# Splitting the twelve q/k projection weights ahead of time during the first FFN, staged through DRAM for the mixing phase

A Trainium2 kernel in Tile, reviewed for correctness before it was run.

## The reference

~~~python
import jax, jax.numpy as jnp
from jax import lax
import numpy as np
D_MODEL = 1024
BATCH = 1
SEQ = 1024
DEPTH = 1
N_META = 16
BLOCK = 128
HEAD_DIM = 64
ROPE_THETA = 10000.0
EPS = 1e-6
NEG_INF = -1e30
SA_HEADS = 8
SA_KV_HEADS = 1
TOPK_MAX = 256
IDX_HEADS = 4
IDX_DIM = 64
SW_HEADS = 8
SW_KV_HEADS = 2
WINDOW = 128
D_FF = 2816
IN_SIZES = (
    SA_HEADS * HEAD_DIM,
    SA_KV_HEADS * HEAD_DIM,
    SA_KV_HEADS * HEAD_DIM,
    IDX_HEADS * IDX_DIM,
    IDX_DIM,
    IDX_HEADS,
    SW_HEADS * HEAD_DIM,
    SW_KV_HEADS * HEAD_DIM,
    SW_KV_HEADS * HEAD_DIM,
    D_MODEL,
    D_MODEL,
)
IN_WIDTH = int(sum(IN_SIZES))
IN_SPLITS = tuple(int(v) for v in np.cumsum(IN_SIZES)[:-1])
kernel_name = "hybrid_dsa_swa_sink_macaron_meta"
def rmsnorm(x, g):
    xf = x.astype(jnp.float32)
    y = xf * lax.rsqrt(jnp.mean(xf * xf, axis=-1, keepdims=True) + EPS)
    return (y * g.astype(jnp.float32)).astype(x.dtype)
def rope(x, pos):
    d = x.shape[-1]
    inv_freq = 1.0 / (ROPE_THETA ** (jnp.arange(0, d, 2, dtype=jnp.float32) / d))
    ang = pos.astype(jnp.float32)[:, None] * inv_freq[None, :]
    cos = jnp.cos(ang)[None, :, None, :].astype(x.dtype)
    sin = jnp.sin(ang)[None, :, None, :].astype(x.dtype)
    x1, x2 = x[..., : d // 2], x[..., d // 2:]
    return jnp.concatenate([x1 * cos - x2 * sin, x2 * cos + x1 * sin], axis=-1)
def swiglu(x, w_gate, w_up, w_down):
    return (jax.nn.silu(x @ w_gate) * (x @ w_up)) @ w_down
def sparse_branch(qa, ka, va, qi, ki, wi, pos, kvalid, topk):
    B, N = qa.shape[0], qa.shape[1]
    NC = N // BLOCK
    scale = HEAD_DIM ** -0.5
    def to_blocks(t):
        return jnp.moveaxis(t.reshape((B, NC, BLOCK) + t.shape[2:]), 1, 0)
    def one_block(args):
        qa_b, qi_b, wi_b, qpos = args
        rel = jax.nn.relu(jnp.einsum('bqhd,bsd->bqhs', qi_b, ki).astype(jnp.float32))
        score = jnp.einsum('bqhs,bqh->bqs', rel, wi_b.astype(jnp.float32))
        admissible = kvalid[None, :] & (pos[None, :] <= qpos[:, None])
        score = jnp.where(admissible[None], score, NEG_INF)
        top_val, top_idx = lax.top_k(score, topk)
        sel_ok = top_val > 0.5 * NEG_INF
        k_sel = jax.vmap(lambda a, i: a[i])(ka, top_idx)
        v_sel = jax.vmap(lambda a, i: a[i])(va, top_idx)
        s = jnp.einsum('bqhd,bqkd->bqhk', qa_b, k_sel).astype(jnp.float32) * scale
        s = jnp.where(sel_ok[:, :, None, :], s, NEG_INF)
        p = jax.nn.softmax(s, axis=-1).astype(va.dtype)
        o = jnp.einsum('bqhk,bqkd->bqhd', p, v_sel)
        return o.reshape(B, BLOCK, SA_HEADS * HEAD_DIM)
    out = lax.map(one_block, (to_blocks(qa), to_blocks(qi), to_blocks(wi), pos.reshape(NC, BLOCK)))
    return jnp.moveaxis(out, 0, 1).reshape(B, N, SA_HEADS * HEAD_DIM)
def swa_branch(qs, ks, vs, sinks, pos, kvalid):
    B, N = qs.shape[0], qs.shape[1]
    NC = N // BLOCK
    G = SW_HEADS // SW_KV_HEADS
    scale = HEAD_DIM ** -0.5
    q = qs.reshape(B, NC, BLOCK, SW_KV_HEADS, G, HEAD_DIM)
    k = ks.reshape(B, NC, BLOCK, SW_KV_HEADS, HEAD_DIM)
    v = vs.reshape(B, NC, BLOCK, SW_KV_HEADS, HEAD_DIM)
    shift = lambda t: jnp.concatenate([jnp.zeros_like(t[:, :1]), t[:, :-1]], axis=1)
    kb = jnp.concatenate([shift(k), k], axis=2)
    vb = jnp.concatenate([shift(v), v], axis=2)
    pos_c = pos.reshape(NC, BLOCK)
    val_c = kvalid.reshape(NC, BLOCK)
    prev_pos = jnp.concatenate([jnp.full((1, BLOCK), -1, pos.dtype), pos_c[:-1]], axis=0)
    prev_val = jnp.concatenate([jnp.zeros((1, BLOCK), bool), val_c[:-1]], axis=0)
    kpos = jnp.concatenate([prev_pos, pos_c], axis=1)
    kval = jnp.concatenate([prev_val, val_c], axis=1)
    diff = pos_c[:, :, None] - kpos[:, None, :]
    mask = kval[:, None, :] & (diff >= 0) & (diff < WINDOW)
    s = jnp.einsum('bcqkgd,bcskd->bckgqs', q, kb).astype(jnp.float32) * scale
    s = jnp.where(mask[None, :, None, None], s, NEG_INF)
    sink = sinks.astype(jnp.float32).reshape(1, 1, SW_KV_HEADS, G, 1, 1)
    m = jnp.maximum(jnp.max(s, axis=-1, keepdims=True), sink)
    e = jnp.exp(s - m)
    p = e / (jnp.sum(e, axis=-1, keepdims=True) + jnp.exp(sink - m))
    o = jnp.einsum('bckgqs,bcskd->bcqkgd', p.astype(vs.dtype), vb)
    return o.reshape(B, N, SW_HEADS * HEAD_DIM)
def setup_inputs(seed: int = 0) -> dict:
    key = jax.random.key(seed)
    ks = jax.random.split(key, 20)
    f32 = jnp.float32
    nrm = lambda k, shape, fan_in: jax.random.normal(k, shape, f32) * (fan_in ** -0.5)
    gain = lambda k, shape: 1.0 + 0.01 * jax.random.normal(k, shape, f32)
    L = DEPTH
    return {
        "x": jax.random.normal(ks[0], (BATCH, SEQ, D_MODEL), f32),
        "meta_tokens": jax.random.normal(ks[1], (N_META, D_MODEL), f32),
        "norm_ffn1": gain(ks[2], (L, D_MODEL)),
        "w_ffn1_gate": nrm(ks[3], (L, D_MODEL, D_FF), D_MODEL),
        "w_ffn1_up": nrm(ks[4], (L, D_MODEL, D_FF), D_MODEL),
        "w_ffn1_down": nrm(ks[5], (L, D_FF, D_MODEL), D_FF),
        "norm_mix": gain(ks[6], (L, D_MODEL)),
        "w_in": nrm(ks[7], (L, D_MODEL, IN_WIDTH), D_MODEL),
        "sinks": 0.5 * jax.random.normal(ks[8], (L, SW_HEADS), f32),
        "w_branch_sparse": nrm(ks[9], (L, SA_HEADS * HEAD_DIM, D_MODEL), SA_HEADS * HEAD_DIM),
        "w_branch_swa": nrm(ks[10], (L, SW_HEADS * HEAD_DIM, D_MODEL), SW_HEADS * HEAD_DIM),
        "w_out": nrm(ks[11], (L, D_MODEL, D_MODEL), D_MODEL),
        "norm_ffn2": gain(ks[12], (L, D_MODEL)),
        "w_ffn2_gate": nrm(ks[13], (L, D_MODEL, D_FF), D_MODEL),
        "w_ffn2_up": nrm(ks[14], (L, D_MODEL, D_FF), D_MODEL),
        "w_ffn2_down": nrm(ks[15], (L, D_FF, D_MODEL), D_FF),
        "norm_final": gain(ks[16], (D_MODEL,)),
    }
def reference(x, meta_tokens, norm_ffn1, w_ffn1_gate, w_ffn1_up, w_ffn1_down, norm_mix, w_in, sinks,
              w_branch_sparse, w_branch_swa, w_out, norm_ffn2, w_ffn2_gate, w_ffn2_up, w_ffn2_down, norm_final):
    B, S, D = x.shape
    topk = min(TOPK_MAX, S // 4)
    n_pad = BLOCK - N_META
    h = jnp.concatenate([
        jnp.zeros((B, n_pad, D), x.dtype),
        jnp.broadcast_to(meta_tokens.astype(x.dtype)[None], (B, N_META, D)),
        x,
    ], axis=1)
    N = h.shape[1]
    pos = jnp.arange(N, dtype=jnp.int32) - n_pad
    kvalid = pos >= 0
    rpos = jnp.maximum(pos, 0)
    idx_scale = (IDX_HEADS ** -0.5) * (IDX_DIM ** -0.5)
    for l in range(DEPTH):
        h = h + 0.5 * swiglu(rmsnorm(h, norm_ffn1[l]), w_ffn1_gate[l], w_ffn1_up[l], w_ffn1_down[l])
        u = rmsnorm(h, norm_mix[l])
        qa, ka, va, qi, ki, wi, qs, ksw, vsw, ga, gb = jnp.split(u @ w_in[l], IN_SPLITS, axis=-1)
        qa = rope(qa.reshape(B, N, SA_HEADS, HEAD_DIM), rpos)
        ka = rope(ka.reshape(B, N, SA_KV_HEADS, HEAD_DIM), rpos)[:, :, 0]
        va = va.reshape(B, N, HEAD_DIM)
        qi = rope(qi.reshape(B, N, IDX_HEADS, IDX_DIM), rpos)
        ki = rope(ki.reshape(B, N, 1, IDX_DIM), rpos)[:, :, 0]
        wi = wi * idx_scale
        qs = rope(qs.reshape(B, N, SW_HEADS, HEAD_DIM), rpos)
        ksw = rope(ksw.reshape(B, N, SW_KV_HEADS, HEAD_DIM), rpos)
        vsw = vsw.reshape(B, N, SW_KV_HEADS, HEAD_DIM)
        o_sparse = sparse_branch(qa, ka, va, qi, ki, wi, pos, kvalid, topk)
        o_swa = swa_branch(qs, ksw, vsw, sinks[l], pos, kvalid)
        merged = (jax.nn.sigmoid(ga) * (o_sparse @ w_branch_sparse[l])
                  + jax.nn.sigmoid(gb) * (o_swa @ w_branch_swa[l]))
        h = h + merged @ w_out[l]
        h = h + 0.5 * swiglu(rmsnorm(h, norm_ffn2[l]), w_ffn2_gate[l], w_ffn2_up[l], w_ffn2_down[l])
    return rmsnorm(h[:, BLOCK:], norm_final)
_drawn_inputs = setup_inputs
def setup_inputs(seed=0):
    import zlib
    import numpy as np
    out = dict(_drawn_inputs(seed))
    spreads = {}
    factors = {'norm_ffn1': 8.0, 'norm_mix': 8.0, 'sinks': 8.0, 'norm_ffn2': 8.0, 'norm_final': 5.712}
    for name, (base, spread) in spreads.items():
        noise = np.random.default_rng([zlib.crc32(name.encode()), seed]).standard_normal(out[name].shape)
        drawn = base * np.exp(spread * noise) if base else spread * noise
        out[name] = __import__('jax').numpy.asarray(drawn.astype(out[name].dtype))
    for name, factor in factors.items():
        out[name] = (out[name] * factor).astype(out[name].dtype)
    return out
~~~

## The kernel before

This version passed the check below.

Parts that the change does not touch are left out, as marked.

~~~python
import heapq
import re
from contextlib import ExitStack
import numpy as np
import concourse.bass as bass
import concourse.tile as tile
from concourse import mybir
from concourse._compat import with_exitstack
F16 = mybir.dt.float16
F32 = mybir.dt.float32
I32 = mybir.dt.int32
U16 = mybir.dt.uint16
AF = mybir.ActivationFunctionType
ALU = mybir.AluOpType
P = 128
D = 1024
KD = D // P
SEQ = 1024
META = 16
T = META + SEQ
DFF = 2816
NF = DFF // P
NB = SEQ // P
HD = 64
TOPK = 256
ORDERED = {mybir.EngineType.PE, mybir.EngineType.DVE, mybir.EngineType.Activation, mybir.EngineType.Pool}
NEG = -1e30
MARK = -3e38
EPS = 1e-6
BYTES = {F16: 2, F32: 4, I32: 4, U16: 2}
WS = 256.0
HS = 0.25
HW = (528, 512)
HS0 = (0, 528, 1040)
SUB_ALL = (((0, 272), (272, 528)), ((0, 512),))
SUB_TOK = (((0, 512),), ((0, 512),))
F_GROUPS = ((0, 6), (6, 12), (12, 18), (18, 22))
# ... lines 38 to 97 left out
TABLES = {AF.Sqrt: 0, AF.Silu: 1, AF.Exp: 2, AF.Tanh: 2, AF.Sign: 2}
# ... lines 99 to 105 left out
class Plan:
# ... lines 107 to 112 left out
    def tile(self, pool, shape, dt, tag, name, bufs, psum=False):
        t = Lazy(shape, dt, lambda: pool.tile(shape, dt, tag=tag, name=name, bufs=bufs), (id(pool), tag), bufs, psum)
# ... lines 115 to 185 left out
    def run(self, keep=(), margin=0.25, early=0.0):
# ... lines 187 to 224 left out
        def grant(key):
            q, f = queues.get(key, ()), free[key]
            while q and f:
# ... lines 228 to 231 left out
                waits[i] -= 1
                if not waits[i]:
                    settle(i)
        for i in range(count):
            if not waits[i]:
                settle(i)
        for key in list(queues):
            grant(key)
        while len(order) < count:
# ... lines 241 to 255 left out
            engine, op, args, kw, busy, done, deps, new, _, shared = items[i]
            if e == "DVE" and shared and pool_till > t:
                busy, done = busy + 0.5, done + 0.5
            elif e == "ACT" and len(args) > 2 and args[2] in TABLES:
                if TABLES[args[2]] != table:
                    table = TABLES[args[2]]
                    busy, done = busy + 1.3, done + 1.3
            clock[e] = t + busy
            end = t + done
            if e == "POOL" and op != "tensor_copy":
                pool_till = end
            if e == "SP":
# ... lines 268 to 272 left out
            for j in users[i]:
                f = items[j][0].name
                lag = 0.04 if f == e else 0.07 + (margin if f == "PE" else 0.0)
                at = t if f == e == "PE" else end + lag
                ready[j] = max(ready[j], at)
                waits[j] -= 1
                if not waits[j]:
                    settle(j)
            for b in dies[i]:
                b.left, b.till = b.left - 1, max(b.till, end + 0.1)
                if b.key in free and not b.left:
                    free[b.key].append(b.till)
                    grant(b.key)
        self.on = False
        self.log = [(when[i], items[i]) for i in order]
        give = lambda x: x.get() if isinstance(x, View) else x
# ... lines 289 to 292 left out
        for b in tiles.values():
            b.seen, b.first, b.uses, b.till = [], None, [], 0.0
        self.items, self.old = [], []
        return max(clock.values())
# ... lines 297 to 307 left out
def layer_kernel(ctx: ExitStack, tc: tile.TileContext, xT, gains, wgu1, wd1, win, wvi, wbs, wbw, wout,
                 wgu2, wd2, sinks, rope, m_swa0, m_swa, m_sp0, eye, out):
    nc = Plan(tc.nc, tc)
    cst = ctx.enter_context(tc.tile_pool(name="cst", bufs=1))
    big = ctx.enter_context(tc.tile_pool(name="big", bufs=1))
    dram = ctx.enter_context(tc.tile_pool(name="dram", bufs=1, space=bass.MemoryType.DRAM))
    ph = {}
    def new(pool, shape, dt, tag=None, name=None, bufs=1):
        return nc.tile(pool, shape, dt, tag or name, name, bufs, pool is ph.get("ps"))
    def open_phase(name):
        ph["stack"] = ExitStack()
        ph["sb"] = ph["stack"].enter_context(tc.tile_pool(name="sb" + name, bufs=1))
        ph["ps"] = ph["stack"].enter_context(
            tc.tile_pool(name="ps" + name, bufs=1, space=bass.MemoryType.PSUM))
# ... lines 322 to 324 left out
    def hp(shape, dt, name):
        return new(big, shape, dt, tag="hp", name=name, bufs=36)
    def ntmp(name):
        return new(big, [P, 528], F32, tag="nt", name=name, bufs=2)
    def tmp(shape, dt, name):
        return new(big, shape, dt, tag="late", name=name, bufs=8)
    atmp = tmp
    def mcst(shape, dt, name, bufs=1):
        return new(ph["sb"], shape, dt, tag=name, name=name, bufs=bufs)
    def mmps(name):
        return new(ph["ps"], [P, 512], F32, tag="mm", name=name, bufs=3)
    def qkps(name):
        return new(ph["ps"], [P, 512], F32, tag="qk", name=name, bufs=2)
    def trps(name):
        if not ph["mix"]:
            return new(ph["ps"], [P, ph["S"], 512], F32, tag="w", name=name, bufs=8 // ph["S"])[:, 0, :]
        return new(ph["ps"], [P, 512], F32, tag="tr", name=name, bufs=2)
    def small(w, name):
        pool = cst if name.startswith("n_") else ph["sb"]
        return new(pool, [P, w], F32, tag=name, name=name, bufs=2)
    def ptile(name):
        return new(ph["sb"], [P, T], F32, tag="P", name=name, bufs=3)
    open_phase("ffn1")
    ph["S"] = 2
    nc.start()
    h = [[hp([P, HW[x]], F32, "h") for _ in range(KD)] for x in range(2)]
    CUT = 272
    for k in range(KD):
        nc.sync.dma_start(h[0][k][:, :CUT], xT[k][:, :CUT])
    g_all = new(cst, [P, 4, KD], F32, name="g_all")
    nc.sync.dma_start(g_all, gains)
    ident = new(cst, [P, P], F32, name="ident")
    nc.sync.dma_start(ident, eye)
    ones = new(cst, [P, 1], F32, name="ones")
    nc.vector.memset(ones, 1.0)
    def load_raw(src, n):
        st = new(big, [P, 1024], F32, tag="wst", name="wst", bufs=2)
        nc.sync.dma_start(st[:, :n], src)
        return st
    def split_w(sp, st, n):
        nc.scalar.activation(sp[:, 0, :n], st[:, :n], AF.Copy, scale=WS)
        nc.vector.scalar_tensor_tensor(sp[:, 1, :n], st[:, :n], WS, sp[:, 0, :n],
                                       op0=ALU.mult, op1=ALU.subtract)
    def wsp_tile():
        return new(big, [P, 2, 1024], F16, tag="wsp", name="wsp", bufs=4)
    def load_w(src, n, st=None):
        if st is None:
            st = load_raw(src, n)
        sp = wsp_tile()
        nc.shift = -300
        split_w(sp, st, n)
        nc.shift = 0
        return sp
    def mm3(ps, w, wcols, xt, xcols, start, stop):
        nc.tensor.matmul(ps, w[:, 0, wcols], xt[:, 0, xcols], start=start, stop=False)
        nc.tensor.matmul(ps, w[:, 0, wcols], xt[:, 1, xcols], start=False, stop=False)
        nc.tensor.matmul(ps, w[:, 1, wcols], xt[:, 0, xcols], start=False, stop=stop)
    def proj(ps, w, u, c0, c1):
        nk = len(u)
        for k in range(nk):
            mm3(ps, w, slice(k * P, (k + 1) * P), u[k], slice(c0, c1), k == 0, k == nk - 1)
    def square_into(k, hk, acc):
        w = hk.shape[1]
        if k == 0:
            nc.scalar.activation(acc[:, :w], hk, AF.Square)
        else:
            sq = ntmp("sq")
            nc.scalar.activation(sq[:, :w], hk, AF.Square)
            nc.vector.tensor_add(acc[:, :w], acc[:, :w], sq[:, :w])
    def new_acc():
        return new(big, [P, 528], F32, tag="acc", name="acc", bufs=2)
    def norm_stats(acc, subs):
        bl = blocks_of(subs)
        nb = len(bl)
        ps = trps("nsum")
        for j, (b0, _) in enumerate(bl):
            nc.tensor.matmul(ps[:, j:j + 1], acc[:, b0:b0 + P], ones, start=True, stop=True)
        a = small(8, "n_a")
        nc.vector.tensor_scalar(a[:, :nb], ps[:, :nb], 1.0 / D, EPS, op0=ALU.mult, op1=ALU.add)
        r = small(8, "n_r")
        nc.scalar.activation(r[:, :nb], a[:, :nb], AF.Sqrt)
        nc.vector.reciprocal(r[:, :nb], r[:, :nb])
        e = small(8, "n_e")
        newton(r[:, :nb], e[:, :nb], a[:, :nb])
        return r
    def newton(r, e, a):
        nc.vector.scalar_tensor_tensor(e, r, -0.5, r, op0=ALU.mult, op1=ALU.mult)
        nc.vector.tensor_mul(e, e, a)
        nc.vector.scalar_tensor_tensor(r, e, 1.5, r, op0=ALU.add, op1=ALU.mult)
    def norm_bcast(r, subs):
        bl = blocks_of(subs)
# ... lines 416 to 424 left out
    def fpage(shape, dt, name):
        return new(ph["sb"], shape, dt, tag="fp", name=name, bufs=19)
    def ftmp(name):
        return new(ph["sb"], [P, 528], F32, tag="ft", name=name, bufs=6)
    def fbtmp(name):
        return new(ph["sb"], [P, 528], F32, tag="fb", name=name, bufs=5)
    def wide(name):
        return new(ph["ps"], [P, ph["S"], 512], F32, tag="w", name=name, bufs=8 // ph["S"])
    def norm_u(r, hs, gi, subs, keep=False, saved=None):
        width = hs[0].shape[1]
        u = [hp([P, 2, width], F16, "u") for _ in range(KD)]
        rb = hp([P, width], F32, "rb") if keep else None
        for s0, s1, ps in norm_bcast(r, subs):
            w = s1 - s0
            for k in (range(KD) if saved is None else (0, 4, 1, 5, 2, 6, 3, 7)):
                if saved is not None and k % 4 < 2:
                    t = saved[k] = ftmp("un")
                else:
                    t = ntmp("un")
                nc.vector.scalar_tensor_tensor(t[:, :w], hs[k][:, s0:s1], g_all[:, gi, k:k + 1], ps[:, :w],
                                               op0=ALU.mult, op1=ALU.mult)
                nc.scalar.activation(u[k][:, 0, s0:s1], t[:, :w], AF.Copy)
                nc.vector.tensor_sub(u[k][:, 1, s0:s1], t[:, :w], u[k][:, 0, s0:s1])
            if keep:
                nc.scalar.activation(rb[:, s0:s1], ps[:, :w], AF.Copy)
        return (u, rb) if keep else u
    def ffn(u, rb, hs, gi, wgu, wd, other_half, passes, saved, before_passes):
        S = ph["S"]
# ... lines 453 to 456 left out
        def split_x(dst, src):
            nc.scalar.activation(dst[:, 0, :], src, AF.Copy)
            nc.vector.tensor_sub(dst[:, 1, :], src, dst[:, 0, :])
        def new_hid(x):
            made[0] += 1
            shape = [P, 2, hs[x][0].shape[1]]
            if made[0] <= 8:
                return tmp(shape, F16, "hid")
            if made[0] <= 11:
                return fpage(shape, F16, "hid")
            if made[0] <= 19:
                return hp(shape, F16, "hid")
            return new(big, shape, F16, tag="nt", name="hid", bufs=2)
        made = [0]
        def halves_of(x):
# ... lines 472 to 482 left out
        def plain_pair(f):
            ws = [pre.pop(0) if pre else load_w(wgu[2 * f + i], 1024) for i in range(4)]
            vals = [None] * 4
            for x in range(2):
                if x == 1:
                    weights[0] = wide_weights(*jobs[0][1:3])
                    fetch(1)
                    t_blocks.extend(make_t())
                for i in range(2):
                    pg = wide("pg")
                    plain(pg, ws[2 * i], u[x], x)
                    s = fbtmp("silu")
                    nc.scalar.activation(tview(s, x), pview(pg, x), AF.Silu, scale=1.0 / WS)
                    if (x, i) == (0, 1):
                        other_half()
# ... lines 498 to 509 left out
        WT = (512, S * wa, 512, S * wa)
        def make_t():
# ... lines 512 to 521 left out
            for i in range(4):
# ... lines 523 to 526 left out
                for lst, t, n in zip(res, combine(*tiles, ftmp("t1")), WT):
                    dst = fpage([P, 2, n], F16, "tb")
                    split_x(dst, t[:, :n])
                    lst.append(dst)
            return res
        def product(ps, w, off, tiles, stride, n, start, stop):
            nk = len(tiles)
            for k in range(nk):
                wc = slice(off + k * P, off + (k + 1) * P)
                for j, (a, y) in enumerate(((0, 0), (0, 1), (1, 0))):
                    for s in range(S):
                        nc.tensor.matmul(ps[:, s, :n], w[:, a, wc], tiles[k][:, y, s * stride:s * stride + n],
                                         start=start and k == 0 and j == 0, stop=stop and k == nk - 1 and j == 2,
                                         skip_group_check=True)
        def sums(s1, s2, s3, s4, a11, a12, a21, a22):
# ... lines 542 to 545 left out
        def parts_of(x1, x2, x3, x4, n):
            return (x1, 0), (x1, n), (x2, 0), (x2, n), (x3, 0), (x3, n), (x4, 0)
        def high(sp, st, n):
            nc.scalar.activation(sp[:, 0, :n], st[:, :n], AF.Copy, scale=WS)
        def low(sp, st, n):
            nc.vector.scalar_tensor_tensor(sp[:, 1, :n], st[:, :n], WS, sp[:, 0, :n],
                                           op0=ALU.mult, op1=ALU.subtract)
        def sum_tiles():
            return [new(ph["sb"], [P, 1024], F32, tag="wS", name=n_, bufs=2) for n_ in ("sa", "sb")]
        def late_tiles():
            return (new(ph["sb"], [P, 2, 1024], F16, tag="ws", name="x3", bufs=2),
                    new(ph["sb"], [P, 2, 512], F16, tag="w4", name="x4", bufs=2))
        def wide_weights(src1, src2):
            r1 = load_raw(src1, 1024)
            r2 = load_raw(src2, 1024)
            x1 = wsp_tile()
            split_w(x1, r1, 1024)
            sa, sb = sum_tiles()
            lo, hi = slice(0, 512), slice(512, 1024)
            sums(sb[:, lo], sa[:, lo], sa[:, hi], sb[:, hi], r1[:, lo], r1[:, hi], r2[:, lo], r2[:, hi])
            x2 = wsp_tile()
            split_w(x2, sa, 1024)
            x3, x4 = late_tiles()
            split_w(x3, sb, 1024)
            split_w(x4, r2[:, hi], 512)
            return parts_of(x1, x2, x3, x4, 512)
        weights, fetched, ready_w = {}, {}, []
        F0 = F_GROUPS[-1][0]
        ND = (NF - F0) * P
# ... lines 575 to 582 left out
        def prepare(i):
            if i == len(jobs):
                ready_w.extend(wsp_tile() for _ in range(2))
                return [(0, lambda op=op, x=x, r=r: op(x, r, 2 * ND)) for x, r in zip(ready_w, fetched.pop(i))
                        for op in (high, low)]
            n = jobs[i][3]
            lo, hi, both = slice(0, n), slice(n, 2 * n), 2 * n
            r1, r2 = fetched.pop(i)
            x1, x2 = wsp_tile(), wsp_tile()
            sa, sb = sum_tiles()
            x3, x4 = late_tiles()
            weights[i] = parts_of(x1, x2, x3, x4, n)
            one, two = n / 750, n / 420
            v = nc.vector
            return [
                (0, lambda: high(x1, r1, both)),
                (one, lambda: v.tensor_add(sb[:, lo], r2[:, lo], r2[:, hi])),
                (0, lambda: high(x4, r2[:, hi], n)),
                (one, lambda: v.tensor_sub(sa[:, lo], sb[:, lo], r1[:, lo])),
                (one, lambda: v.tensor_sub(sa[:, hi], r1[:, lo], r2[:, lo])),
                (0, lambda: high(x2, sa, both)),
                (one, lambda: v.tensor_sub(sb[:, hi], r1[:, hi], sa[:, lo])),
                (two, lambda: low(x1, r1, both)),
                (one, lambda: low(x4, r2[:, hi], n)),
                (0, lambda: fetch(i + 1)),
                (0, lambda: high(x3, sb, both)),
                (two, lambda: low(x2, sa, both)),
                (two, lambda: low(x3, sb, both)),
            ]
        todo, tail = [], []
        def pump(t):
            while todo and t > 0:
                cost, step = todo.pop(0)
                step()
                t -= cost
        def drain():
            pump(1e9)
        def fast(weights, blocks, order):
            a11, a12, s2, s3, s1, s4, a22 = weights
            b11, b21, b22, t1, t2, t3, t4 = blocks
            what = {"p1": ("pa", a11, b11, wa, wa, True), "p6": ("pb", s2, t2, wa, wa, True),
                    "p7": ("pc", s3, t3, wb, wb, True), "p5": ("pd", s1, t1, wb, wb, True),
                    "c11": ("pa", a12, b21, wa, wa, False), "p74": ("pc", a22, t4, wa, wa, False),
                    "p53": ("pd", s4, b22, wb, wb, False), "p3": ("pb", s4, b22, wb, wb, True)}
            banks = {}
            share = sum(c for c, _ in todo) / len(order)
            for name in order:
                bank, w, tiles, stride, n, start = what[name]
                if bank not in banks:
                    banks[bank] = wide(bank)
                ps = banks[bank]
                product(ps, *w, tiles, stride, n, start, True)
                pump(share)
                yield name, ps[:, :, :n]
            drain()
        UP = ("p1", "p6", "p7", "p5", "c11", "p74", "p53")
        DOWN = ("p1", "p7", "p5", "p6", "c11", "p74", "p53")
        turn = [0]
        def ranked(step):
            def go():
                was, nc.shift = nc.shift, -300
                step()
                nc.shift = was
            return go
        def joint(blocks, order):
            i = turn[0]
            turn[0] += 1
            own = [(c, ranked(step)) for c, step in prepare(i + 1)]
            todo.extend(own[:7] + tail[:4] + own[7:10] + tail[4:] + own[10:])
            tail.clear()
            return fast(weights.pop(i), blocks, order)
        def half_products(m, blocks, first, done):
            make = fbtmp if m else ftmp
            for what, ps in joint(blocks, UP):
                if what == "p1":
                    base = fbtmp("base")
                    nc.scalar.activation(va(base), ps, AF.Copy)
                elif what == "p6":
                    nc.vector.tensor_add(va(base), ps, va(base))
                elif what == "c11":
                    first(ps)
                elif what == "p7":
                    c22 = make("c22")
                    nc.vector.tensor_add(vb(c22), ps, va(base)[:, :, :wb])
                elif what == "p5":
                    nc.vector.tensor_add(vb(c22), ps, vb(c22))
                    done(3, c22, vb(c22))
                elif what == "p74":
                    c21 = make("c21")
                    nc.vector.tensor_add(va(c21), ps, va(base))
                    done(2, c21, va(c21))
                else:
                    c12 = va(base)[:, :, :wb]
                    nc.vector.tensor_add(c12, ps, c12)
                    done(1, base, c12)
        def urgent(steps):
            for step in steps:
                nc.shift = -200
                yield step
                nc.shift = 0
        def first_products(m, blocks, first, done):
            for what, ps in urgent(joint(blocks, FIRST)):
                if what == "p1":
                    base = fbtmp("base")
                    nc.scalar.activation(va(base), ps, AF.Copy)
                elif what == "p3":
                    c12 = ftmp("c12")
                    nc.scalar.activation(vb(c12), ps, AF.Copy)
                elif what == "c11":
                    first(ps)
                elif what == "p7":
                    c22 = ftmp("c22")
                    nc.vector.tensor_add(vb(c22), ps, va(base)[:, :, :wb])
                elif what == "p5":
                    nc.vector.tensor_add(vb(c22), ps, vb(c22))
# ... lines 698 to 708 left out
        def gate_part(blocks):
            gates = [None] * 4
            def first(ps):
                t = ftmp("g11")
                nc.scalar.activation(va(t), ps, AF.Silu, scale=1.0 / WS)
                gates[0] = (t, va(t))
            def done(i, t, v):
                if i == 1:
                    c = ftmp("g12")
                    nc.scalar.activation(vb(c), v, AF.Silu, scale=1.0 / WS)
                    gates[1] = (c, vb(c))
                else:
                    nc.scalar.activation(v, v, AF.Silu, scale=1.0 / WS)
                    gates[i] = (t, v)
            half_products(0, blocks, first, done)
            return gates
        def up_part(blocks, gates):
            def done(i, v):
                g = gates[i][1]
                nc.vector.scalar_tensor_tensor(g, v, HS / WS, g, op0=ALU.mult, op1=ALU.mult)
            half_products(1, blocks, lambda ps: done(0, ps), lambda i, t, v: done(i, v))
            return [g[0] for g in gates]
# ... lines 731 to 733 left out
        DS = 0.5 / (HS * WS)
        def fast_down(d, blocks):
            for what, ps in joint(blocks, DOWN):
                if what == "p1":
                    base = fbtmp("base")
                    nc.scalar.activation(va(base), ps, AF.Copy, scale=DS)
                elif what == "p6":
                    nc.vector.scalar_tensor_tensor(va(base), ps, DS, va(base), op0=ALU.mult, op1=ALU.add)
# ... lines 742 to 751 left out
        for f0, f1 in F_GROUPS:
            for f in range(f0, f1, 2):
                if f:
                    jobs.append(("u", wgu[2 * f + 1], wgu[2 * f + 3], 512))
                if f == f1 - 2 and f1 < NF or f0 < f < f1 - 2 or f == f0 < f1 - 2:
                    jobs.append(("g", wgu[2 * f + 4], wgu[2 * f + 6], 512))
            n = (f1 - f0) // 2 * P
# ... lines 759 to 762 left out
        def split_later(lst, t, x, when=None):
            dst = new_hid(x)
            lst.append(dst)
            n = dst.shape[2]
            when = todo if when is None else when
            when.append((0, lambda: nc.scalar.activation(dst[:, 0, :], t[:, :n], AF.Copy)))
            when.append((0.7, lambda: nc.vector.tensor_sub(dst[:, 1, :], t[:, :n], dst[:, 0, :])))
        def first_pair():
            sl = ((0, 0, 272), (0, 272, 528), (1, 0, 512))
            width = [c1 - c0 for _, c0, c1 in sl]
            acc = [new_acc(), new_acc()]
            u = [[hp([P, 2, HW[x]], F16, "u") for _ in range(KD)] for x in range(2)]
            un = [[hp([P, 528], F32, "tu") if k < 4 else tmp([P, 528], F32, "tu") for k in range(KD)], []]
            vals = [None] * 4
            sp = [wsp_tile() for _ in range(4)]
            r_, a_, rb, sums_ = {}, {}, {}, {}
            def squares(s):
# ... lines 780 to 877 left out
        def first_gate(blocks):
            gates = [None] * 4
            def first(ps):
                t = ftmp("g11")
                nc.scalar.activation(va(t), ps, AF.Silu, scale=1.0 / WS)
# ... lines 883 to 888 left out
        FIRST = ("p1", "p3", "c11", "p7", "p5", "p6", "p74")
# ... lines 890 to 929 left out
        before_passes()
        ready = None
        for x, subs, done in passes:
            c0, c1 = subs[0][0], subs[-1][1]
            full = c1 - c0 == hs[x][0].shape[1]
            acc = new_acc()
            for d in range(KD):
                if d % 2 == 0:
                    pair = ready_w.pop(0) if ready_w else load_w(pair_src(d // 2), 2 * ND)
                w = pair[:, :, d % 2 * ND:(d % 2 + 1) * ND]
                if ph["mix"]:
# ... lines 941 to 946 left out
                    if d == 0:
                        warm = small(1, "n_warm")
                        nc.scalar.activation(warm, acc[:, :1], AF.Sqrt)
                    if ready and d == 0:
                        r = norm_stats(*ready[:2])
                    if ready and d == 1:
                        ready[2](r)
                    continue
                ps = wide("pdn")
# ... lines 956 to 963 left out
                if d == 0:
                    warm = small(1, "n_warm")
                    nc.scalar.activation(warm, acc[:, c0:c0 + 1], AF.Sqrt)
                if ready and d == 0:
                    r = norm_stats(*ready[:2])
                if ready and d == 1:
                    ready[2](r)
            ready = acc, subs, done
        return acc
    raws = [load_raw(wgu1[0], 1024)]
    for k in range(KD):
        nc.sync.dma_start(h[0][k][:, CUT:], xT[k][:, CUT:HS0[1]])
    raws.append(load_raw(wgu1[1], 1024))
    for i in (2, 3):
        raws.append(new(ph["sb"], [P, 1024], F32, tag="wS", name="wst", bufs=2))
        nc.sync.dma_start(raws[i], wgu1[i])
    for k in range(KD):
        nc.sync.dma_start(h[1][k], xT[k][:, HS0[1]:])
    u2 = []
    hsp = new(dram, [KD, P, T], F32, name="hspill")
    def mix_norm(x, r):
        u2.append(norm_u(r, h[x], 1, SUB_ALL[x]))
        for k in range(KD):
            nc.sync.dma_start(hsp[k][:, HS0[x]:HS0[x + 1]], h[x][k])
    def to_mix():
        close_phase()
# ... lines 990 to 994 left out
    for lst, i in ((cos, 0), (sin, 1)):
        for x in range(2):
            t = hp([P, HW[x]], F32, "cs")
            nc.sync.dma_start(t, rope[i][:, HS0[x]:HS0[x + 1]])
            lst.append(t)
    msk0 = mcst([P, META + P], F32, "msk0")
    nc.sync.dma_start(msk0, m_swa0)
    msk1 = mcst([P, 2 * P], F32, "msk1")
    nc.sync.dma_start(msk1, m_swa)
    sp0 = mcst([P, META + P], F32, "sp0")
    nc.sync.dma_start(sp0, m_sp0)
    snk = mcst([P, 8], F32, "snk")
    nc.sync.dma_start(snk, sinks.to_broadcast([P, 8]))
    snk8 = mcst([P, 8], F32, "snk8")
    nc.vector.tensor_scalar(snk8, snk, 8.0, None, op0=ALU.mult)
    def rope_split(w1, w2, x, subs):
        ys = [tmp([P, 2, 528], F16, "ry") for _ in range(2)]
        o = subs[0][0]
        for c0, c1 in subs:
            w = c1 - c0
            p1 = mmps("rp1")
            proj(p1[:, :w], w1, u2[x], c0, c1)
            p2 = mmps("rp2")
            proj(p2[:, :w], w2, u2[x], c0, c1)
            for y, a, b, op in ((ys[0], p1, p2, ALU.subtract), (ys[1], p2, p1, ALU.add)):
                t1 = tmp([P, 528], F32, "rt1")
                t2 = tmp([P, 528], F32, "rt2")
                nc.vector.tensor_mul(t1[:, :w], a[:, :w], cos[x][:, c0:c1])
                nc.vector.tensor_mul(t2[:, :w], b[:, :w], sin[x][:, c0:c1])
                nc.gpsimd.tensor_tensor(out=t1[:, :w], in0=t1[:, :w], in1=t2[:, :w], op=op)
                nc.scalar.activation(y[:, 0, c0 - o:c1 - o], t1[:, :w], AF.Copy)
                nc.gpsimd.tensor_sub(y[:, 1, c0 - o:c1 - o], t1[:, :w], y[:, 0, c0 - o:c1 - o])
        return ys
    def stack_q(ys, qt):
        scr = new(dram, [2, 2, P, 512], F16, tag="qscr", name="qscr", bufs=3)
        for half in range(2):
            nc.sync.dma_start(scr[:, half].rearrange("l r t -> r l t"), ys[half][:, :, :512])
        rows = scr.rearrange("l h (p j) t -> (l h p) j t", j=4)
        for i in range(2):
            nc.sync.dma_start(qt[i], rows[:, 2 * i:2 * i + 2, :])
    def stack_k(ys, kts, w):
        scr = new(dram, [2, P, 2, w], F16, tag=f"kscr{w}", name="kscr")
        for half in range(2):
            nc.sync.dma_start(scr[half], ys[half][:, :, :w])
        rows = scr.rearrange("h (p j) l t -> (h p) j l t", j=4)
        for j in range(4):
            for dup in range(2):
                nc.sync.dma_start(kts[j][64 * dup:64 * dup + 64, :, :w], rows[:, j])
    def q_half(w1, w2, x):
        qt = [hp([P, 2, 512], F16, "q") for _ in range(2)]
        c0 = META if x == 0 else 0
        stack_q(rope_split(w1, w2, x, ((c0, c0 + 512),)), qt)
        return qt
    kt = [[hp([P, 2, HW[x]], F16, "k") for _ in range(4)] for x in range(2)]
    qi, qs, qa = [], [], []
    VW = 196
    vt = mcst([P, 2, NB + 1, 192], F16, "vt")
    wi = mcst([P, NB, 4], F32, "wi")
    wn = mcst([P, NB, 4], F32, "wn")
    def k_half(x):
        w1, w2 = load_w(win[0], 1024), load_w(win[1], 1024)
        stack_k(rope_split(w1, w2, x, SUB_ALL[x]), kt[x], HW[x])
    def q_groups(xs, first, n):
        res = [[] for _ in xs]
        for g in range(n):
            w1 = load_w(win[first + 2 * g], 1024)
            w2 = load_w(win[first + 2 * g + 1], 1024)
            for lst, x in zip(res, xs):
                lst.append(q_half(w1, w2, x))
        return res
    def v_half(x):
        wv = [load_w(wvi[:, :5 * VW], 5 * VW), load_w(wvi[:, 5 * VW:], 3 * VW)]
        for j in (range(5) if x == 0 else range(5, NB + 1)):
            c0 = 0 if j == 0 else META + P * (j - 1) - HS0[x]
            m = META if j == 0 else P
            ps = qkps("pv_t")
            n = 0
            for k in range(KD):
                w, kk = (wv[0], k) if k < 5 else (wv[1], k - 5)
                for a, b in ((0, 0), (1, 0), (0, 1)):
                    nc.tensor.matmul(ps[:m, :VW], u2[x][k][:, a, c0:c0 + m], w[:, b, kk * VW:(kk + 1) * VW],
                                     start=n == 0, stop=n == 3 * KD - 1)
                    n += 1
            nc.scalar.activation(vt[:m, 0, j, :], ps[:m, :192], AF.Copy, scale=1.0 / WS)
            nc.vector.scalar_tensor_tensor(vt[:m, 1, j, :], ps[:m, :192], 1.0 / WS, vt[:m, 0, j, :],
                                           op0=ALU.mult, op1=ALU.subtract)
            if j:
                nc.vector.tensor_scalar(wi[:, j - 1, :], ps[:, 192:196], 1.0 / (16 * WS), None, op0=ALU.mult)
                if by_drop(j - 1):
                    nc.vector.tensor_scalar(wn[:, j - 1, :], ps[:, 192:196], -1.0 / (16 * WS), None,
                                            op0=ALU.mult)
    def by_drop(b):
        return P * (b + 1) + META - TOPK < TOPK
    def v_meta(col_of):
        vm = mcst([P, 2, 512], F16, "vm")
        nc.gpsimd.memset(vm, 0.0)
        for hh in range(8):
            o = col_of(hh)
            nc.sync.dma_start(vm[16 * hh:16 * hh + 16, :, 64 * hh:64 * hh + 64], vt[0:16, :, 0, o:o + 64])
        return vm
    def pieces(w):
        n = -(-w // 512)
        step = -(-w // (n * 16)) * 16
        return [(c, min(w, c + step)) for c in range(0, w, step)]
    def qk(ps, qs, hh, b, head, c0, c1):
        lhs = qs[b // 4][hh // 4][(hh % 4) // 2][:, hh % 2, (b % 4) * P:(b % 4 + 1) * P]
        for x in range(2):
            s0, s1 = max(c0, HS0[x]), min(c1, HS0[x + 1])
            if s0 < s1:
                for hl in range(2):
                    nc.tensor.matmul(ps[:, s0 - c0:s1 - c0], lhs, kt[x][head][:, hl, s0 - HS0[x]:s1 - HS0[x]],
                                     start=hl == 0, stop=hl == 1)
    KA, KI, KS = 0, 1, 2
    sc = {}
    def score(b):
        w = META + P * (b + 1)
        raw = new(ph["sb"], [P, w], F32, tag=f"sc{b}", name=f"sc{b}")
        view = raw[:, ::-1] if by_drop(b) else raw
        wq = wn if by_drop(b) else wi
        for c0, c1 in pieces(w):
# ... lines 1115 to 1125 left out
        nc.vector.tensor_tensor(out=view[:, w - P:], in0=view[:, w - P:], in1=sp0[:, META:],
                                op=ALU.subtract if by_drop(b) else ALU.add)
        sc[b] = (raw, view)
    def by_max(b):
        w = META + P * (b + 1)
        raw, view = sc[b]
        drop = by_drop(b)
        for r in range((w - TOPK if drop else TOPK) // 8):
            m8 = small(8, f"m8_{b}")
            nc.vector.max(m8, raw)
            nc.vector.match_replace(out=raw, in_to_replace=m8, in_values=raw, imm_value=MARK)
        nc.vector.tensor_scalar(raw, raw, -2e38, NEG, op0=ALU.is_lt if drop else ALU.is_gt, op1=ALU.mult)
        if w - TOPK < P:
            nc.vector.tensor_add(view[:, w - P:], view[:, w - P:], sp0[:, META:])
    def search(bs):
# ... lines 1141 to 1147 left out
        def accept(bias):
            s = st("S", F32, 2)
            for j, b in enumerate(bs):
                w = META + P * (b + 1)
                junk = new(ph["sb"], [P, T], F16, tag="jk", name="jk", bufs=1)
                nc.scalar.activation(junk[:, :w], sc[b][0], AF.Sign, bias=bias[:, j:j + 1],
                                     accum_out=s[:, j:j + 1])
# ... lines 1155 to 1173 left out
        for j, b in enumerate(bs):
            w = META + P * (b + 1)
            junk = new(ph["sb"], [P, T], F16, tag="jk", name="jk", bufs=1)
            nc.vector.tensor_scalar(out=junk[:, :w], in0=sc[b][0], scalar1=val.bitcast(F32)[:, j:j + 1],
                                    scalar2=None, op0=ALU.is_gt, op1=ALU.add, accum_out=cnt[:, j:j + 1])
# ... lines 1179 to 1513 left out
_ORDER = ["xT", "gains", "wgu1", "wd1", "win", "wvi", "wbs", "wbw", "wout", "wgu2", "wd2", "sinks", "rope",
          "m_swa0", "m_swa", "m_sp0", "eye"]
def kernel(**inputs):
# ... lines 1517 to 1521 left out
    for name in _ORDER:
        arr = np.ascontiguousarray(r[name])
        arrays[f"in_{name}_dram"] = arr
        args.append(nc.dram_tensor(f"in_{name}_dram", arr.shape, mybir.dt.from_np(arr.dtype),
                                   kind="ExternalInput").ap())
    args.append(nc.dram_tensor("out_0_dram", (D, SEQ), F32, kind="ExternalOutput").ap())
# ... lines 1528 to 1533 left out
~~~

## The change

The mixing phase used to load each q/k block of `win` as fp32 and split it into an fp16 high and low part on the critical path, with `k_half` splitting its two blocks again for each token half. The change does this once, in the background of the first FFN. A generator, `chores()`, hands one small batch of steps to each `joint` product: first a load of `win[m]`, then the two split instructions and a store to a DRAM tile `wready{m}`. In the mixing phase `load_ready(m)` then only fetches the finished fp16 pair, and the staging tiles share the existing 4 KiB `wS` slots so that no SBUF is added.

~~~diff
--- before.py
+++ after.py
@@ -366,8 +366,24 @@
         nc.vector.scalar_tensor_tensor(sp[:, 1, :n], st[:, :n], WS, sp[:, 0, :n],
                                        op0=ALU.mult, op1=ALU.subtract)
     def wsp_tile():
         return new(big, [P, 2, 1024], F16, tag="wsp", name="wsp", bufs=4)
+    ready = {}
+    def load_ready(m):
+        sp = wsp_tile()
+        nc.sync.dma_start(sp, ready[m])
+        return sp
+    def chores():
+        for m in range(12):
+            raw = new(ph["sb"], [P, 1024], F32, tag="wS", name="raw", bufs=2)
+            yield [(0, lambda: nc.sync.dma_start(raw, win[m]))]
+            sp = new(ph["sb"], [P, 2, 1024], F16, tag="wS", name="pre", bufs=2)
+            ready[m] = new(dram, [P, 2, 1024], F16, name=f"wready{m}")
+            yield [(0, lambda: nc.scalar.activation(sp[:, 0, :], raw, AF.Copy, scale=WS)),
+                   (1.2, lambda: nc.vector.scalar_tensor_tensor(sp[:, 1, :], raw, WS, sp[:, 0, :],
+                                                                op0=ALU.mult, op1=ALU.subtract)),
+                   (0, lambda: nc.sync.dma_start(ready[m], sp))]
+    chore = chores()
     def load_w(src, n, st=None):
         if st is None:
             st = load_raw(src, n)
         sp = wsp_tile()
@@ -648,8 +664,10 @@
             i = turn[0]
             turn[0] += 1
             own = [(c, ranked(step)) for c, step in prepare(i + 1)]
             todo.extend(own[:7] + tail[:4] + own[7:10] + tail[4:] + own[10:])
+            if gi == 0 and not nc.on and i % 1 == 0:
+                todo.extend(next(chore, []))
             tail.clear()
             return fast(weights.pop(i), blocks, order)
         def half_products(m, blocks, first, done):
             make = fbtmp if m else ftmp
@@ -1051,15 +1069,14 @@
     vt = mcst([P, 2, NB + 1, 192], F16, "vt")
     wi = mcst([P, NB, 4], F32, "wi")
     wn = mcst([P, NB, 4], F32, "wn")
     def k_half(x):
-        w1, w2 = load_w(win[0], 1024), load_w(win[1], 1024)
+        w1, w2 = load_ready(0), load_ready(1)
         stack_k(rope_split(w1, w2, x, SUB_ALL[x]), kt[x], HW[x])
     def q_groups(xs, first, n):
         res = [[] for _ in xs]
         for g in range(n):
-            w1 = load_w(win[first + 2 * g], 1024)
-            w2 = load_w(win[first + 2 * g + 1], 1024)
+            w1, w2 = load_ready(first + 2 * g), load_ready(first + 2 * g + 1)
             for lst, x in zip(res, xs):
                 lst.append(q_half(w1, w2, x))
         return res
     def v_half(x):
~~~

## The check

The check is the build for the chip, then a run in the instruction-level simulator with its race detector on. The run must end, and the outputs must be finite and agree with the reference within bounds. The ways it can end:

A. it passes
B. a data race: two accesses to the same memory (SBUF, PSUM or DRAM) that nothing orders, a PSUM bank conflict among them
C. a semaphore race: a wait that different increments can meet, or an increment or clear that is not ordered with a wait and can change what the wait sees
D. deadlock or hang: instructions wait on each other for ever, whether the build finds the cycle, the simulator stops, or the run times out
E. NaN or inf turns up in an output or on the way
F. wrong values: finite, but they differ from the reference by more than the check allows
G. a read of memory that was never written or still holds another tile's data, or an access out of bounds
H. the build refuses the kernel: no space, an operand or instruction that the hardware rules do not allow, or a check of the builder such as low-precision accumulation
I. the chip stops the program with an error

## The review, before the run

**Slots of tag `wS` (highest risk).** The tag has `bufs=2`. `sum_tiles()` already takes both slots in every full `prepare(i)` for `sa` and `sb`. The change adds `raw` and `pre` (called `sp` in the generator) to the same tag and spreads them over two successive `joint` calls.

The order of first writes in code follows from `todo.extend(own[:7] + ... + own[10:])`, with `todo.extend(next(chore, []))` after it:

- Joint i: `sb`, `sa` are written and fully read (the last reads are `low(x2, sa, both)` and `low(x3, sb, both)`). Then `dma_start(raw, win[m])` takes one freed slot.
- Joint i+1: `v.tensor_add(sb[:, lo], ...)` takes the other slot. Then `v.tensor_sub(sa[:, lo], sb[:, lo], r1[:, lo])` needs a third.
- After those steps come the chore's `activation(sp[:, 0, :], raw, ...)` and the `scalar_tensor_tensor` that reads `raw`.

At the first write of `sa`, the two slots hold `raw` and the new `sb`.

- `sb` cannot be freed. Its upper half is written from `sa` (`sb[:, hi], r1[:, hi], sa[:, lo]`) and is read later by `high(x3, sb, both)` and `low(x3, sb, both)`.
- `raw` cannot be freed before its two readers. Both need `sp`, whose first write stands behind that of `sa` in the same tag.

So `sa` waits for `raw`, `raw` waits for `sp`, and `sp` waits for `sa`. Three tiles are live in two slots, with a fourth queued.

Reordering other ready work does not help, because first writes within a tag keep code order. The `ranked` shift of -300 does not help either. The conflict arises on the first pair of successive unplanned joints and needs no special timing. A two-slot scheme could load, split and store within one joint, or use another tag.

**Does the path run?** The guard is `gi == 0 and not nc.on`. The visible loop gives 10 `u` jobs and 10 `g` jobs. The hidden lines probably add four down jobs for each of the three full groups, about 32 in all. The generator needs 24 calls. If only the first one or two joints are planned, about 30 remain. If far fewer ran, `ready[m]` would raise a KeyError while tracing. That is possible but less likely.

**Closures.** The lambdas capture `m`, `raw` and `sp` late. `fast` ends with `drain()`, and each consumer exhausts the generator. Every step therefore runs before the next `next(chore)`. Safe.

**Name `ready`.** `ffn` assigns its own local `ready = None`. The dictionary read by `chores` and `load_ready` is the outer one. Safe.

**DRAM tiles.** Each `wready{m}` has its own tag, is written by one store and is read later by `load_ready`. Tile orders the store before the load. `k_half` reading blocks 0 and 1 twice is harmless. Safe.

**Shapes, dtypes, indices.** `raw` is 1024 fp32, 4096 bytes per partition. `pre` is 2×1024 fp16, also 4096 bytes. `[P, 2, 1024]` matches `wsp_tile()` and the stored layout. Two k blocks, four `qa`, two `qi` and four `qs` blocks make 12, which fits `range(12)`. Safe.

**Numerics.** The scale `WS`, the fp16 copy and the residual are the same instructions as in `split_w`. Values would be unchanged.

**PSUM and semaphores.** No PSUM tile is added. Tile generates every wait. Safe.

**Least trust:** the `tag="wS"`, `bufs=2` staging tiles in `chores()`, with `raw` held across a joint boundary.

Chances: A 11%, B 1%, C 1%, D 76%, E 1%, F 2%, G 2%, H 6%, I 0%.

Forecast: D.

## The result

The version deadlocked.

~~~text
DeadlockException: Deadlock detected!
Tile wst_1384 (needed by I-1385, InstDMACopy from kernel.py::152) is waiting for a slot of tag 'wst' (without tag= or offset=, a tile's tag is its name) of pool 'big' (bufs=2); all of that tag's slots are held by wst_1126, wst_1128.
Tile sa_1224 (needed by I-1295, InstTensorTensor from kernel.py::152) is waiting for a slot of tag 'wS' of pool 'sbffn1' (bufs=2); all of that tag's slots are held by raw_1011, sb_1225.
If the tiles on a line above must be live at the same time, raise bufs= for their tag or give some of them another tag.
  line 1545, in kernel: with tile.TileContext(nc) as tc:
~~~

## The repair

A later version passed the same check. Against the failing version:

~~~diff
--- before.py
+++ after.py
@@ -367,27 +367,38 @@
                                        op0=ALU.mult, op1=ALU.subtract)
     def wsp_tile():
         return new(big, [P, 2, 1024], F16, tag="wsp", name="wsp", bufs=4)
     ready = {}
     def load_ready(m):
         sp = wsp_tile()
         nc.sync.dma_start(sp, ready[m])
         return sp
     def chores():
-        for m in range(12):
-            raw = new(ph["sb"], [P, 1024], F32, tag="wS", name="raw", bufs=2)
-            yield [(0, lambda: nc.sync.dma_start(raw, win[m]))]
-            sp = new(ph["sb"], [P, 2, 1024], F16, tag="wS", name="pre", bufs=2)
-            ready[m] = new(dram, [P, 2, 1024], F16, name=f"wready{m}")
-            yield [(0, lambda: nc.scalar.activation(sp[:, 0, :], raw, AF.Copy, scale=WS)),
-                   (1.2, lambda: nc.vector.scalar_tensor_tensor(sp[:, 1, :], raw, WS, sp[:, 0, :],
-                                                                op0=ALU.mult, op1=ALU.subtract)),
-                   (0, lambda: nc.sync.dma_start(ready[m], sp))]
+        def fetch(c):
+            raw = new(big, [P, 528], F32, tag="acc", name="raw", bufs=2)
+            return raw, (0, lambda: nc.sync.dma_start(raw[:, :512], win[c // 2][:, c % 2 * 512:c % 2 * 512 + 512]))
+        def split(c, raw):
+            sp = new(big, [P, 2, 528], F16, tag="acc", name="pre", bufs=2)
+            if c % 2 == 0:
+                ready[c // 2] = new(dram, [P, 2, 1024], F16, name=f"wready{c // 2}")
+            dst = ready[c // 2][:, :, c % 2 * 512:c % 2 * 512 + 512]
+            return [(0, lambda: nc.scalar.activation(sp[:, 0, :512], raw[:, :512], AF.Copy, scale=WS)),
+                    (0.7, lambda: nc.vector.scalar_tensor_tensor(sp[:, 1, :512], raw[:, :512], WS, sp[:, 0, :512],
+                                                                 op0=ALU.mult, op1=ALU.subtract)),
+                    (0, lambda: nc.sync.dma_start(dst, sp[:, :, :512]))]
+        raw, step = fetch(0)
+        yield [step]
+        for c in range(24):
+            done = split(c, raw)
+            if c < 23:
+                raw, step = fetch(c + 1)
+                done.append(step)
+            yield done
     chore = chores()
     def load_w(src, n, st=None):
         if st is None:
             st = load_raw(src, n)
         sp = wsp_tile()
         nc.shift = -300
         split_w(sp, st, n)
         nc.shift = 0
         return sp
~~~

## Why

**The fault.** `chores()` puts its two staging tiles in a tag that another user already fills. Both `raw` and `pre` are made with `tag="wS"` and `bufs=2`. `sum_tiles()` takes both slots of that tag for `sa` and `sb` in each full `prepare`. In addition, `raw` is loaded in one `yield` and read in the next, so it stays live from one `joint` call into the following one.

**Order of first writes in the tag.** `joint` appends the chore after its own steps (`todo.extend(next(chore, []))`), and `drain()` empties `todo` before the next call. Over a load joint and the joint after it, the code order is:

1. `nc.sync.dma_start(raw, win[m])`, at the end of the load joint, first writes `raw`.
2. `v.tensor_add(sb[:, lo], r2[:, lo], r2[:, hi])`, in the next joint, first writes `sb`.
3. `v.tensor_sub(sa[:, lo], sb[:, lo], r1[:, lo])` first writes `sa`.
4. `nc.scalar.activation(sp[:, 0, :], raw, ...)` first writes `pre` and is the first reader of `raw`.

`raw` and `sb` hold the two slots, and `sa` waits. The holder `raw` comes earlier in code than `sa`, but its two readers come later. The first of them writes `pre`, which needs a slot of the same tag and is queued behind `sa`. The second reads `sp`, so it follows the first.

`sb` cannot be freed either. Its upper half is computed from `sa` (`sb[:, hi], r1[:, hi], sa[:, lo]`), and `high(x3, sb, both)` and `low(x3, sb, both)` read it after that.

Serving `pre` before `sa` at that point would not help, because both slots are already taken.

**The tool's lines.** The second line states this directly: `sa_1224` waits on `wS`, whose slots are "held by raw_1011, sb_1225". The waiting instruction is an InstTensorTensor, which fits the `tensor_sub` that first writes `sa`.

The `wst` line is probably a consequence. `prepare` reads `r1` and `r2` in steps that write or follow `sa`, so the raw weight tiles cannot be released and a later load finds no slot. The body of `fetch` in `ffn` is left out, so this link is inferred.

**What the repair changes.** The cure is the move of `raw` and `pre` to `tag="acc"`, whose slots `sa` and `sb` never use. In the code shown, `sa` and `sb` then have `wS` to themselves during the joints.

The order inside the new generator also matters. `split(c, raw)` comes before `fetch(c + 1)` in each step list, so when the first write of `pre` comes up, the generator's own tiles in the tag are the old `raw` and at most an earlier `pre` whose store is finishing. The next `raw` takes what the split releases. With the two swapped, two `raw` tiles would hold both slots and `pre` would wait for ever (not run).

`raw` still crosses a joint boundary in the repaired version. In the failing version the crossing was harmful because `raw` and `pre` shared their tag with `sa` and `sb`.

The 512-column chunks follow from the smaller slot: `acc` tiles are 528 fp32 columns, 2112 bytes, and `[P, 2, 528]` fp16 is the same size. Joining a split with the next load keeps the generator at 25 steps for 24 chunks. The cost of 0.7 is pacing and has nothing to do with the deadlock.

No check was silenced, and the repaired version passed the whole check.

**Not settled.** The message does not say which joint or which `m` was stuck. It is also not shown whether a separate tag for `pre` alone would have been enough.

## On a chip

The tool raised the deadlock while the kernel was being built, so no program existed for a chip to run. The fault is more than a checker's objection: by the code, once `raw` and `sb` hold the two slots, neither `sa` nor `pre` can be given a slot of that tag without overwriting data still needed. This rests on the tool message and the code; nothing was run on a chip.

## The review in hindsight

The review was right, and it named the same tiles as the tool's `wS` line; it did not foresee the `wst` line. The deciding step was listing the first writes of tag `wS` across two successive `joint` calls instead of within one: "At the first write of `sa`, the two slots hold `raw` and the new `sb`." It then closed both ways out. `sb` depends on `sa`, and the readers of `raw` need `sp`, whose first write stands behind that of `sa`.

It offered "use another tag" as one way out, and the repair did that.

The remark that the conflict arises on the first pair of unplanned joints follows from the code, but the message does not confirm the trip. The review left open whether there are enough joints to run the generator. The repaired version consumes 25 steps and passed, which indicates that there are. The forecast has no real flaw.

## What to carry to other kernels

When background work borrows an existing tag, list the first writes of that tag over at least two trips, with the old users included, and count the live tiles against `bufs`. A tile loaded in one trip and read in the next holds its slot through everything the old users allocate in between, unless its reader can be scheduled ahead of that. Check too whether its reader must first obtain a slot of the same tag; if so, and no slot is free for it, the reader cannot release the tile that blocks the queue. A matching slot size shows that the memory fits, not that the lifetimes do.
